# A change to a kernel

A Trainium2 kernel in raw Bass. Each change is traced through the code before it is run; then its result is given, and at the end why.

## The inputs

From the reference program:

~~~python
D_MODEL = 1024
BATCH = 1
SEQ = 512
DEPTH = 1
ATT_GROUPS = ((128, 1), (512, 4), (2048, 16))
ATT_HEADS_PER_GROUP = 4
ATT_HEADS = ATT_HEADS_PER_GROUP * len(ATT_GROUPS)
ATT_HEAD_DIM = 128
ATT_BLOCK = 128
ATT_W = ATT_HEADS * ATT_HEAD_DIM
ATT_OUT_W = ATT_HEADS_PER_GROUP * ATT_HEAD_DIM
RET_HEADS = 4
RET_QK_DIM = D_MODEL // RET_HEADS
RET_V_DIM = 2 * D_MODEL // RET_HEADS
RET_QK_W = RET_HEADS * RET_QK_DIM
RET_V_W = RET_HEADS * RET_V_DIM
RET_CHUNK = 128
D_FF = 4 * D_MODEL
IN_SPLITS = (ATT_W, ATT_W, ATT_W, RET_QK_W, RET_QK_W, RET_V_W, RET_V_W, D_MODEL, D_MODEL)
IN_W = sum(IN_SPLITS)
EPS = 1e-6
DEPTH_2 = 2
N_A_LAYERS = DEPTH_2 // 2
N_B_LAYERS = DEPTH_2 - N_A_LAYERS
EXPAND = 2
CONV_D = EXPAND * D_MODEL
CONV_WIDTH = 3
N_HEADS = 16
HEAD_DIM = D_MODEL // N_HEADS
N_KV_GROUPS = 4
HEADS_PER_GROUP = N_HEADS // N_KV_GROUPS
ATTN_D = N_HEADS * HEAD_DIM
KV_D = N_KV_GROUPS * HEAD_DIM
N_BRANCH = 3
N_KV_STREAMS = 6
ROT_DIM = HEAD_DIM // 4
N_LOCAL = 2
def setup_inputs(seed=0):
    out = dict(first_inputs(seed))
    for name, value in second_inputs(seed + 1).items():
        if name != "x":
            out[name + "_2"] = value
    return out
def setup_inputs(seed=0):
    import zlib
    import numpy as np
    out = dict(_drawn_inputs(seed))
    spreads = {}
    factors = {'norm1_g': 2.975,
     'q_norm_g': 8.0,
     'k_norm_g': 8.0,
     'ret_gn_g': 7.076,
     'ret_gn_b': 7.146,
     'norm2_g': 2.84,
     'a_norm_2': 21.392,
     'kv_norm_2': 64.0,
     'cmp_pos_k_2': 64.0,
     'cmp_w1_k_2': 27.696,
     'cmp_w2_k_2': 28.568,
     'cmp_pos_v_2': 124.109,
     'b_norm_2': 64.0,
     'final_norm_2': 162.093,
     'w_kv_2': 3.305,
     'cmp_w1_v_2': 8.0,
     'cmp_w2_v_2': 6.757,
     'b_w_in_2': 3.22,
     'b_w_out_2': 3.173}
    for name, (base, spread) in spreads.items():
        noise = np.random.default_rng([zlib.crc32(name.encode()), seed]).standard_normal(out[name].shape)
        drawn = base * np.exp(spread * noise) if base else spread * noise
        out[name] = jnp.asarray(drawn.astype(out[name].dtype))
    for name, factor in factors.items():
        out[name] = (out[name] * factor).astype(out[name].dtype)
    return out
~~~

## The kernel

This version passes the check below. Parts that the changes do not touch are left out, as marked.

~~~python
from contextlib import ExitStack
import numpy as np
import concourse.bass as bass
from concourse import mybir
F32 = mybir.dt.float32
F32R = mybir.dt.float32r
BF16 = mybir.dt.bfloat16
ALU = mybir.AluOpType
ACT = mybir.ActivationFunctionType
AX = mybir.AxisListType.X
S = 512
D = 1024
EPS = 1e-6
BIG = 1e30
NRAW = 3
# ... lines 16 to 19 left out
VECS = {}
_at = 0
for _name, _n in (("norm1_g", 8), ("norm2_g", 8), ("a_norm_2", 8), ("kv_norm_2", 8), ("b_norm_2", 8),
                  ("q_norm_g", 12), ("k_norm_g", 12), ("ret_gn_g", 16), ("ret_gn_b", 16), ("a_conv_w_2", 48),
                  ("cmp_pos_k_2", 32), ("cmp_pos_v_2", 32)):
# ... lines 25 to 27 left out
def constants():
# ... lines 29 to 66 left out
        cm.append(np.where(ok, 0, -BIG).astype(f))
        if qb == 0:
            keep = ok.astype(f)
# ... lines 70 to 98 stand in the diff
    names = [(*key, half) for half in range(2)]
    for half in range(2):
        chunk(names[half], matrix, r0 + half * 512, 4, c0, 512, kind)
    for b in range(4):
        TILES[(*key, b)] = (form, tuple(names), b, 512, 8, xs, freed)
def lay_out():
    for g in range(3):
        for part, off in (("q", 0), ("k", 1536), ("v", 3072)):
# ... lines 107 to 109 left out
        for part, off in (("rq", 4608), ("rk", 5632)):
# ... lines 111 to 139 left out
    for c in range(2):
        chunk(("pa", c), "w_proj_a", 0, 4, c * 512, 512)
        for j in range(4):
            col(("pa", c, j), ("pa", c), j * 128, 4, ("oa",), "out_d")
    for c in range(4):
        chunk(("wo", c), "w_out", 0, 8, c * 256, 256)
# ... lines 146 to 155 stand in the diff
    for c in range(8):
        for n, part in ((1, "c"), (2, "u"), (0, "b"), (3, "z")):
            chunk((part, c), "a_w_in_2", 0, 8, n * 2048 + c * 256, 256)
            for j in range(2):
                col((part, c, j), (part, c), j * 128, 8, ("x", 2), "out_d")
    for c in range(8):
        chunk(("ao", c), "a_w_out_2", 0, 16, c * 128, 128)
        col(("ao", c, 0), ("ao", c), 0, 16, ("cy",), "out_d")
    for part, n in (("ck", 0), ("cv", 1), ("ks", 2), ("kw", 4)):
# ... lines 165 to 168 left out
    for part in "kv":
# ... lines 170 to 173 left out
    for p in range(2):
        for c in range(2):
            chunk(("nq", p, c), "b_w_in_2", p, 8, c, 256, "heads")
            for ii in range(2):
                col(("nq", p, c * 2 + ii), ("nq", p, c), ii * 128, 8, ("x", 4), "out_a")
    for c in range(4):
        chunk(("nz", c), "b_w_in_2", 0, 8, 1072 + c * 256, 256)
        for j in range(2):
            col(("nz", c * 2 + j), ("nz", c), j * 128, 8, ("x", 4), "out_a")
    for c in range(2):
# ... lines 184 to 195 stand in the diff
    for x in range(_wide):
        _held[_next + x] = _c
    _next = (_next + _wide) % 4
# ... lines 199 to 228 stand in the diff
    out = []
    for new in AFTER.get(name, []):
        if new[0] == "seven":
            out.append(("part", *new[1:]))
        elif new in PIECES:
            out += [("w_piece", new, x) for x in range(4)]
        elif name not in LATE and new not in PIECED:
            out.append(("w", NTH[new]))
    return out
# ... lines 238 to 249 left out
    for half in range(2):
# ... lines 251 to 258 left out
def whole(*keys):
# ... lines 260 to 270 left out
    at = ROOT[s]
# ... lines 272 to 277 left out
def skewed(items):
    active, out = [], []
    items = list(items)
    while items or active:
# ... lines 282 to 289 left out
        for a in active:
            parts.append(a.pop(0))
            if a:
                left.append(a)
        active = started + left
        out.append(parts)
# ... lines 296 to 319 stand in the diff
def make_order():
    o = [("warm", i) for i in range(WARM[0])]
    for b in range(2):
# ... lines 323 to 333 left out
        for part in "qk":
# ... lines 335 to 338 left out
        at = len(main)
# ... lines 340 to 374 left out
    first, second = steps(("wo", 0, 0)), steps(("wo", 0, 1))
# ... lines 376 to 397 left out
    main += flat([steps(("nz", f)) for f in range(4)])
# ... lines 399 to 408 left out
    fill = [steps(("nz", f)) for f in range(4, 8)] + [steps_of("bo", 0, b, half) for b in range(3) for half in range(2)]
# ... lines 410 to 538 left out
    key = (name, c, b)
# ... lines 540 to 548 left out
for _p in range(2):
    for _qb in range(4):
        for _ip in range(0, 4, 4 if _qb == 0 else 2):
            for _n in range(2):
                _cnt = (4, 2, 1, 1)[_qb]
                _g = LAST_GROUP[_p, _qb] = (_p, _qb, _n, _ip)
                GROUPS[_g] = []
                FIRST_GROUP.setdefault((_p, _qb), _g)
                for _i in range(_ip, _ip + (4 if _qb == 0 else 2), _cnt):
                    GROUPS[_g].append(len(UNITS))
                    UNITS.append((_p, _qb, _n, _i, _cnt))
# ... lines 560 to 566 stand in the diff
        0: [('warm', 6), ('warm', 24), ('warm', 4), ('warm', 16), ('warm', 23), ('warm', 14), ('warm', 20), ('warm', 11), ('warm', 25), ('warm', 8), ('warm', 1), ('warm', 10), ('warm', 19), ('warm', 7), ('warm', 17), ('turn_x', 0, 0), ('warm', 3), ('warm', 2), ('warm', 21), ('warm', 15), ('warm', 9), ('warm', 26), ('warm', 0), ('warm', 12), ('turn_x', 1, 0), ('turn_x', 0, 1), ('warm', 27), ('warm', 13), ('warm', 5), ('warm', 18), ('warm', 22), ('turn_x', 1, 1)],
        5: [('turn_x', 2, 0)], 6: [('turn_x', 2, 1)], 16: [('turn_x', 2, 3)], 17: [('turn_x', 2, 2)],
        42: [('turn_qk', 'q', 0, 2)], 53: [('turn_qk', 'q', 0, 0)], 61: [('turn_qk', 'q', 0, 3)],
# ... lines 570 to 925 left out
    for (first, last), own in STRETCHES.items():
# ... lines 927 to 942 left out
        self.sems, self.at, self.count, self.newest = {}, {}, {}, None
# ... lines 944 to 947 left out
    def tell(self, name, *key, by=1):
        self.count[name] = self.count.get(name, 0) + by
        self.at[name, *key] = self.count[name]
        self.newest = name, self.count[name]
        return self.sem(name), by
    def told(self, name, *key):
        return self.sem(name), self.at[name, *key] if self.counted else 1
# ... lines 955 to 957 left out
        name, value = self.at["end", phase, engine] if self.counted else (next(iter(self.sems)), 1)
# ... lines 959 to 963 left out
    def wait_ge(self, sem, value):
        if self.passed.get(id(sem), 0) < value:
            self.passed[id(sem)] = value
            if self.e is not None:
                self.e.wait_ge(sem, value)
class Counted:
    def then_inc(self, sem, by):
        return self
# ... lines 972 to 976 left out
class Ring:
    def __init__(self, numbers, held):
        self.numbers, self.held, self.n, self.got = numbers, held, 0, {}
    def take(self, key, leaves):
        b = self.numbers[self.n % len(self.numbers)]
        self.n += 1
        self.got[key] = b
        before = self.held.get(b)
        self.held[b] = leaves
        return b, before
# ... lines 987 to 989 left out
def program(nc, ctx, a, out):
    S_ = Signals(nc, ctx)
    tell, told, ended = S_.tell, S_.told, S_.ended
# ... lines 993 to 1006 left out
    xl = sb("xl", [128, 8, S], F32R)
# ... lines 1008 to 1022 left out
    def v_(name, j=None):
        lo, hi = VECS[name]
# ... lines 1025 to 1031 left out
    with ExitStack() as top:
# ... lines 1033 to 1040 left out
        with ExitStack() as mid:
# ... lines 1042 to 1047 left out
            with ExitStack() as ph:
# ... lines 1049 to 1053 left out
                st = sb("st", [128, 4, 48], F32, ph)
# ... lines 1055 to 1068 left out
    with ExitStack() as ph:
        hh = sb("hh", [128, 16, S], F32R, ph)
        hl = sb("hl", [128, 16, S], F32R, ph)
# ... lines 1072 to 1125 left out
    gained = [tmp[2], tmp[3], tmp45[:, 0, :], tmp45[:, 1, :]]
    idb, cab = cb[:, 0:128], cb[:, 128:256]
    Ab = nqu[0][:, :, :].rearrange("p (a b) (c d) -> p a b c d", a=2, c=2)
# ... lines 1129 to 1134 stand in the diff
        if at < 4:
            where = 2 * k + at // 2, slice(at % 2 * 256, at % 2 * 256 + 256)
            return [t[:, where[0], where[1]] for t in (xh, xl)]
        return [t[:, k, (at - 4) * 256:(at - 3) * 256] for t in (xeh, xel)]
    def raw_half(name):
        at = SLOT[PLACE[name]]
        return raw[at // 2][:, at % 2 * 1024:at % 2 * 1024 + 1024]
    def split_half(name):
        at = WSLOT[name]
        return [t[at // 2][:, at % 2 * 1024:at % 2 * 1024 + 1024] for t in (wh, wl)]
    def shot_place(g, piece):
        return {"11": tmp[2 + g % 2], "21": tmp[g % 2], "22": tmp[4], "12": tmp[5]}[piece]
    def piece_before(f, g, piece):
        back = f * 4 + g - (2 if piece in ("11", "21") else 1)
        return (*divmod(back, 4), piece) if back >= 0 else None
    def two(ap):
        return ap.rearrange("p (t q) -> p t q", t=2)
# ... lines 1152 to 1154 left out
    def rs_half(piece):
        T = int(piece[1]) - 1
        return rs[:, T * 256:(T + 1) * 256].unsqueeze(1).broadcast_to([128, 2, 256])
    def h_pieces(f, k):
        return [("hl", f, k // 4, f"{k % 4 // 2 + 1}{T}") for T in (1, 2)]
    held = {}
    rings = {}
    def new_rings():
        held.clear()
# ... lines 1164 to 1171 stand in the diff
    last = {("bo", 1, b) for b in range(4)}
    def ring_of(key):
        return "main_n" if key in late else "main_k" if key in kv_late else "bo" if key in last else "main"
    def bank_of(ring, key):
        return banks[rings[ring].got[key]]
    def tile_bank(key):
        return bank_of(ring_of(key), key)
# ... lines 1179 to 1213 left out
    def xo(b, c=None):
        return oT[:, slice(0, 8) if c is None else slice(4 * c, 4 * c + 4), b * 128:(b + 1) * 128]
# ... lines 1216 to 1219 left out
        return list(GROUPS)[GROUP_AT[G] - 3] if GROUP_AT[G] >= 3 else None
    def x_event(s, k):
        return (("xT", 0, k), ("out_d", ("wo", k // 2, k % 2)), ("out_d", ("down", 1, k, 0)), ("out_d", ("ao", k, 0)))[s]
# ... lines 1223 to 1231 stand in the diff
        r, hi, lo = r[:, 0:m], hi[:, 0:m], lo[:, 0:m]
        if CHUNKS[n][6] == "heads":
            return [(r.rearrange("p (k f i c) -> p i k f c", k=8, f=2, i=2)[:, i],
                     *(t.rearrange("p (k i f c) -> p i k f c", k=8, f=2, i=2)[:, i] for t in (hi, lo)))
                    for i in range(2)]
        return [(r, hi, lo)]
    LAST_UNIT = {(x[0], x[1]): u for u, x in enumerate(UNITS)}
    LAST_P0 = max(u for u, x in enumerate(UNITS) if x[0] == 0)
    CMP = [(p, qb) for p in range(2) for qb in range(4)]
    def follow(engine, *parts):
        named = {f.__name__.rstrip("_"): f for f in parts}
        for what, *k in own_order(engine, named):
            named[what](*k)
# ... lines 1245 to 1251 left out
    def tensor(e):
# ... lines 1253 to 1275 left out
        def sum_squares(s):
            bank = take("ssq", ("ssq", s), ("root", s))
            w.wait_ge(*told("square", 0, "ones"))
            w.wait_ge(*told("sum_square", s, "lo"))
            e.matmul(bank[:, :], ones_r[:, :], rsl1[:, 0, :], start=True, stop=False)
            e.matmul(bank[:, :], ones_r[:, :], rsl1[:, 1, :], start=False, stop=True).then_inc(*tell("ssq", s))
        def mm(key, k):
            form, names, at, C, K, xs, freed = TILES[key]
# ... lines 1284 to 1289 left out
            elif name in PIECED:
                w.wait_ge(*told("lo", name, kk * CHUNKS[PLACE[name]][5] // 512))
            elif kk == 0 or name == SPLIT[0]:
                w.wait_ge(*told("lo", name))
# ... lines 1294 to 1296 left out
            if xs == ("x", 0):
                for b in range(4) if form == "col" else (at,):
                    w.wait_ge(*told("xl", 0, *x_part(b, k)))
# ... lines 1300 to 1305 left out
            W = CHUNKS[PLACE[name]][5]
            hi, lo = (t[j][:, kk * W:(kk + 1) * W] for t in (wh, wl))
            if form in ("row", "turned"):
# ... lines 1309 to 1311 left out
                else:
                    w.wait_ge(*told("xh", "turned", k))
                    w.wait_ge(*told("xl", "turned", k))
                    h, l = (t[:, at * 128:(at + 1) * 128] for t in (xht[:, k, :], turned_low(k)))
                trio = (h, hi), (h, lo), (l, hi)
            else:
                o = bank[0:C, :]
                hi, lo = hi[:, at:at + C], lo[:, at:at + C]
                trio = (hi, h), (hi, l), (lo, h)
            for n, (p, q) in enumerate(trio):
# ... lines 1322 to 1324 left out
            elif kk == kn - 1 and LAST[name] == key:
                m.then_inc(*tell("half", name))
        def seven(f, g, n):
# ... lines 1328 to 1337 stand in the diff
            for t in range(2):
                for k in range(4):
                    w.wait_ge(*(told("xl", 1, k + 4, "sums") if X_PART[n] > 3 else told("xl", 1, k + 4 * (X_PART[n] > 1))))
                    c = slice(k * 256 + t * 128, k * 256 + t * 128 + 128)
                    h, l = x_sum(n, k)
                    for x, (p, q) in enumerate(((hi, h), (hi, l), (lo, h))):
# ... lines 1344 to 1346 left out
            m.then_inc(*tell("tile", ("seven", f, g, n)))
# ... lines 1348 to 1509 left out
        def cmp_values(p, qb):
# ... lines 1511 to 1513 left out
            if (p, qb) != CMP[0]:
                w.wait_ge(*told("gathered_a", *CMP[CMP.index((p, qb)) - 1]))
# ... lines 1516 to 1518 left out
        def scores_n(u):
# ... lines 1520 to 1522 left out
            two = [take("scores_n", ("scores_n", u, f), ("exp_n", u, f)) for f in range(2)]
# ... lines 1524 to 1533 left out
        def masks_n(u):
            p, qb, n, i0, cnt = UNITS[u]
            N = (qb + 1) * 128
            for j in range(cnt):
                for f in range(2):
                    bank = bank_of("scores_n", ("scores_n", u, f))
                    m = e.matmul(bank[:, (j + 1) * N - 128:(j + 1) * N], idb, cab, start=False, stop=j == cnt - 1)
                    if j == cnt - 1:
                        m.then_inc(*tell("scores_n", u, f))
# ... lines 1543 to 1564 left out
        def end(phase):
            S_.close(phase, "pe")
# ... lines 1567 to 1569 left out
    def scalar(e):
# ... lines 1571 to 1576 left out
        def after(phase, *engines):
            for x in engines or ("pe", "act", "dve"):
                w.wait_ge(*ended(phase, x))
        e.dma_start(vec[:, 0:8], a["vecs"][:, 0:8]).then_inc(*tell("dec", "gain", by=16))
        w.wait_ge(*told("eps"))
        act(rs[:, 0:1], eps[:, 0:1], ACT.Sqrt)
        def w_(j):
            name = CHUNK_AT[j]
            n = PLACE[name]
            w.wait_ge(*told(f"raw{SLOT[n]}", n))
            for old in BEFORE.get(name, ()):
                w.wait_ge(*told(*chunk_read(old)))
            for r, hi, _ in split_views(name, raw[SLOT[n]], wh[WSLOT[name]], wl[WSLOT[name]]):
                m = e.copy(hi, r)
            m.then_inc(*tell("hi", name))
        def w_piece(name, x):
            n = PLACE[name]
            w.wait_ge(*told(f"raw{SLOT[n]}", n))
            for old in BEFORE.get(name, ()):
                w.wait_ge(*told(*chunk_read(old)))
# ... lines 1597 to 1622 stand in the diff
            w.wait_ge(*(told("st_out", f, g, c) if c == "12" else told("st_out", f, g, c, "relu")))
            act(t[:, :], t[:, :], ACT.Square).then_inc(*tell("up_sq", f, g, c))
            if f:
                w.wait_ge(*told("tile", ("down", 0, 7, 0)))
            else:
                after("mix")
            w.wait_ge(*told("up_sq", f, g, c))
            e.copy(h_part(hh, g, c), two(t[:, :])).then_inc(*tell("hh", f, g, c))
# ... lines 1631 to 1634 left out
        def x_norm(b):
# ... lines 1636 to 1640 left out
            act(xr[:, b, 1:2], xr[:, b, 0:1], ACT.Sqrt, bias=eps[:, 0:1], scale=1.0 / D).then_inc(*tell("sd", "x", b))
        def x_in(b, j):
# ... lines 1643 to 1653 left out
            if (b, j) == (2, 3):
                e.dma_start(dist[:, :], a["c_dist"]).then_inc(*tell("dist", by=16))
# ... lines 1656 to 1659 left out
        def x_again():
            after("ret")
            for b in range(4):
                e.dma_start(xa[:, b, :], a["x"][0, b * 128:(b + 1) * 128, :]).then_inc(*tell("dist", "x_again", b, by=16))
        def x_raw(k):
            w.wait_ge(*told("x_raw", k))
            w.wait_ge(*told("tile", ("v", 2, 3)))
            e.copy(xT[:, k, :], bank_of("aux", ("x_raw", k))[:, :]).then_inc(*tell("xT", 0, k))
        def sum_split(s):
            w.wait_ge(*told("sum_square", s, 7))
            w.wait_ge(*told("xl", s, 5))
            e.copy(rsl1[:, 0, :], tmp[5][:, :]).then_inc(*tell("square", s, "hi"))
        def square(s, k):
# ... lines 1673 to 1676 left out
            if k >= 3:
                w.wait_ge(*told("sum_square", s, k - 2))
# ... lines 1679 to 1681 left out
            elif s == 2:
                w.wait_ge(*told("sum_square", 1, 7))
                for c in ("11", "12", "21", "22"):
                    w.wait_ge(*told("hl", 1, 3, c))
                w.wait_ge(*told("hl", 1, 2, "21"))
# ... lines 1687 to 1689 left out
        def root(s):
            w.wait_ge(*told("ssq", s))
            if s == 2:
                w.wait_ge(*told("st_out", 1, 3, "21", "relu"))
            elif s == 3:
                w.wait_ge(*told("out_d", ("z", 7, 1)))
            act(rs[:, :], bank_of("ssq", ("ssq", s))[:, :], ACT.Sqrt, bias=eps[:, 0:1], scale=1.0 / D).then_inc(
# ... lines 1697 to 1748 left out
        def normed(H):
# ... lines 1750 to 1856 left out
        def down(f, k, _):
# ... lines 1858 to 1864 left out
        def z_gate(c, j):
# ... lines 1866 to 1986 left out
        def nz(f):
# ... lines 1988 to 2025 left out
        def end(phase):
            S_.close(phase, "act")
            if phase == "att":
                after("att")
                e.dma_start(dec[:, :], dec_v[:, 0, :]).then_inc(*tell("dec", 0, by=16))
# ... lines 2031 to 2035 left out
    def vector(e):
        w = Queue(e)
        def stt(o, x, s, y, op0, op1):
            return e.scalar_tensor_tensor(out=o, in0=x, scalar=s, in1=y, op0=op0, op1=op1)
# ... lines 2040 to 2079 left out
            e.tensor_copy(blocks(turned_low(k), 4), order(xl[:, k, :], 4)).then_inc(*tell("xl", "turned", k))
        def sum_split(s):
            w.wait_ge(*told("square", s, "hi"))
            e.tensor_tensor(rsl1[:, 1, :], tmp[5][:, :], rsl1[:, 0, :], ALU.subtract).then_inc(*tell("sum_square", s, "lo"))
# ... lines 2084 to 2090 left out
                e.tensor_tensor(tmp[5][:, :], tmp[5][:, :], tmp[k % 2][:, :], ALU.add).then_inc(*tell("sum_square", s, k))
# ... lines 2092 to 2184 left out
        def normed(H):
# ... lines 2186 to 2191 left out
        def mix_zero():
# ... lines 2193 to 2211 left out
        def mix_sum():
# ... lines 2213 to 2223 left out
        def mix_parts(g):
# ... lines 2225 to 2235 left out
        def mix_add(h):
# ... lines 2237 to 2241 left out
        def ret_qk(part, h, j):
            key = (part, h, j)
            hi, lo = ret_slot(part, j)
# ... lines 2245 to 2247 left out
        def rv(h, b):
            key = ("rv", h, b)
            hi, lo = ret_values(h)
# ... lines 2251 to 2267 left out
        def decay_parts(h, kb):
            w.wait_ge(*told("out_a", "decay", h, kb))
            decayed, low = ret_low(kb)
# ... lines 2271 to 2278 left out
        def ret_norm(h, qb):
# ... lines 2280 to 2283 left out
            e.tensor_scalar(ret_out(h)[:, qb, :], bank[:, :], b[:, 6:7], b[:, 9:10], ALU.subtract, ALU.mult).then_inc(
                *tell("oN", h, qb))
        def gated_ret(h, jj):
# ... lines 2287 to 2290 left out
            e.tensor_scalar(t2, bank_of("aux", ("gated_ret", h, jj))[:, :], v_("ret_gn_g", f), v_("ret_gn_b", f),
                            ALU.mult, ALU.add).then_inc(*tell("ret_gain", h, jj))
        def gated_mul(h, jj):
# ... lines 2294 to 2297 left out
        def gated_low(h, jj):
            w.wait_ge(*told("orh", h, jj))
            e.tensor_tensor(orl[:, jj, :], gated[:, jj, :], orh[:, jj, :], ALU.subtract).then_inc(*tell("orl", h, jj))
        def pb(h, c, j):
            if h:
# ... lines 2303 to 2305 left out
                e.tensor_tensor(yb[:, f, :], yb[:, f, :], tile_bank(key)[:, :], ALU.add).then_inc(*tell("out_d", key))
        def split_oa(h):
            w.wait_ge(*told("oah", h))
            e.tensor_tensor(oal[:, h, :], oa[:, h, :], oah[:, h, :], ALU.subtract).then_inc(*tell("oal", h))
# ... lines 2310 to 2314 left out
        def pa(c, j):
# ... lines 2316 to 2322 left out
            e.tensor_tensor(sg[:, :], sg[:, :], yb[:, f, :], ALU.add).then_inc(*tell("y", f))
        def pa_low(c, j):
            f = c * 4 + j
            w.wait_ge(*told("yh", f))
            e.tensor_tensor(yl[:, f, :], qk[f][:, :], yh[:, f, :], ALU.subtract).then_inc(*tell("yl", f))
        def add_x(key, k, s, gname):
# ... lines 2329 to 2333 left out
            elif key[1]:
                w.wait_ge(*told("out_d", ("down", 0, k, 0)))
            else:
                w.wait_ge(*told("square", 1, k))
            e.tensor_tensor(xT[:, k, :], xT[:, k, :], tile_bank(key)[:, :], ALU.add).then_inc(*tell("out_d", key))
# ... lines 2339 to 2342 left out
            if k >= 3:
                w.wait_ge(*told("xl", s, k - 3))
# ... lines 2345 to 2349 left out
        def low(s, k):
            if s == 1:
                t, v = tmp[2 + k % 3], between[:, k % 2, :]
                w.wait_ge(*told("xh", 1, k))
                if k < 4:
                    e.tensor_tensor(xl[:, 2 * k, 0:256], t[:, 0:256], xh[:, 2 * k, 0:256], ALU.subtract)
                    w.wait_ge(*told("xh", 1, k, "sums"))
                    e.tensor_tensor(xl[:, 2 * k, 256:512], v[:, 0:256], xh[:, 2 * k, 256:512], ALU.subtract).then_inc(
                        *tell("xl", 1, k))
                else:
                    e.tensor_tensor(xl[:, 2 * k - 7, :], t[:, :], xh[:, 2 * k - 7, :], ALU.subtract).then_inc(*tell("xl", 1, k))
                    w.wait_ge(*told("xh", 1, k, "sums"))
                    e.tensor_tensor(xel[:, k - 4, :], v[:, 0:768], xeh[:, k - 4, :], ALU.subtract).then_inc(*tell("xl", 1, k, "sums"))
                return
            w.wait_ge(*told("xh", s, k))
            e.tensor_tensor(xl[:, k, :], tmp[2 + k % 3][:, :], xh[:, k, :], ALU.subtract).then_inc(*tell("xl", s, k))
        def wo(c, j):
# ... lines 2367 to 2370 left out
            if k >= 2:
                w.wait_ge(*(told("xl", 1, k - 2, "sums") if k >= 6 else told("xl", 1, k - 2)))
            if k < 4:
                e.tensor_tensor(v[:, 0:256], t[:, 0:256], t[:, 256:512], ALU.subtract).then_inc(*tell("x_sum", k))
# ... lines 2375 to 2377 left out
            stt(v[:, 0:256], xT[:, k - 4, 256:512], v_("norm2_g", k - 4), t[:, 256:512], ALU.mult, ALU.subtract).then_inc(
# ... lines 2379 to 2381 left out
            stt(v[:, 256:512], xT[:, k - 4, 0:256], minus_g[:, k - 4:k - 3], v[:, 0:256], ALU.mult, ALU.add).then_inc(
                *tell("x_sum", k, "x_least"))
            w.wait_ge(*told("x_sum", k, "x_least"))
            e.tensor_tensor(v[:, 512:768], t[:, 0:256], v[:, 256:512], ALU.add).then_inc(*tell("x_sum", k))
        def down(f, k, _):
            add_x(("down", f, k, 0), k, 2, "a_norm_2" if f else None)
        def ao(k, _):
            add_x(("ao", k, 0), k, 3, "kv_norm_2")
        def part(f, g, n):
# ... lines 2391 to 2413 stand in the diff
                *tell("hl", f, g, c))
        def c_(c, j):
# ... lines 2416 to 2422 left out
        def u(c, j):
# ... lines 2424 to 2429 left out
            w.wait_ge(*(told("cyl", f - 4) if f >= 4 else told("xl", 2, 7)))
            e.tensor_scalar(t[:, :], p[:, 2:], v_("a_conv_w_2", 32 + f), None, ALU.mult).then_inc(*tell("conv", f, 0))
            w.wait_ge(*told("conv", f, 0))
            stt(t[:, :], p[:, 1:S + 1], v_("a_conv_w_2", 16 + f), t[:, :], ALU.mult, ALU.add).then_inc(*tell("conv", f, 1))
            w.wait_ge(*told("conv", f, 1))
            stt(t[:, :], p[:, 0:S], v_("a_conv_w_2", f), t[:, :], ALU.mult, ALU.add).then_inc(*tell("conv", f, 2))
# ... lines 2436 to 2443 left out
        def z(c, j):
# ... lines 2445 to 2447 left out
            w.wait_ge(*(told("cy", f - 2) if f >= 2 else told("ssq", 2)))
            e.tensor_tensor(t2[:, :], tile_bank(key)[:, :], rs[:, :], ALU.mult).then_inc(*tell("out_d", key))
        def z_gate(c, j):
# ... lines 2451 to 2455 left out
        def z_low(c, j):
            f = c * 2 + j
            w.wait_ge(*told("cyh", f))
            e.tensor_tensor(cyl[:, f, :], tmp[2 + f % 4][:, :], cyh[:, f, :], ALU.subtract).then_inc(*tell("cyl", f))
# ... lines 2460 to 2470 left out
        def place(part, p):
# ... lines 2472 to 2491 left out
        def key_in(n, p):
# ... lines 2493 to 2495 left out
            w.wait_ge(*(told("rope", "k", 0, p) if n else told("xl", 3, 7)))
            stt(t[:, :], tile_bank(key)[:, :], NSA_SCALE, rs[:, :], ALU.mult, ALU.mult).then_inc(*tell("out_d", key))
# ... lines 2498 to 2504 left out
        def rope_k(n, p):
# ... lines 2506 to 2515 left out
            e.tensor_tensor(ksf[:, n, p, :], ksf[:, n, p, :], t[:, :], ALU.add).then_inc(*tell("rope_done", "k", n, p))
# ... lines 2517 to 2559 left out
        def cmp_scores(p, qb):
# ... lines 2561 to 2575 left out
            e.tensor_tensor(sv, sv, wt[:, 0:8].unsqueeze(2).broadcast_to([128, 8, 32]), ALU.subtract).then_inc(
                *tell("cmp_mask", "sub", p, qb))
        def cmp_norm(p, qb):
# ... lines 2579 to 2586 left out
            e.tensor_reduce(wt[:, 8:16], sv, AX, ALU.add).then_inc(*tell("cmp_den", p, qb, 0))
# ... lines 2588 to 2599 left out
        def cmp_turn(p, qb):
            w.wait_ge(*told("pc_hi", p, qb))
            e.tensor_tensor(pcs[p][64:128, qb, :], bank_of("cmp_n", ("cmp_turn", p, qb))[0:64, :], pcs[p][0:64, qb, :],
                            ALU.subtract).then_inc(*tell("pc_lo", p, qb))
        def split_k(p):
            w.wait_ge(*told("split_hi", "k", p))
            e.tensor_tensor(ksT[:, :, p, :], ksf[:, :, p, :], k_hi(p), ALU.subtract).then_inc(*tell("split_lo", "k", p))
        def split_q(p, qb):
            c = slice(qb * 128, qb * 128 + 128)
            w.wait_ge(*told("split_hi", "q", p, qb))
            e.tensor_tensor(nqr[p][:, :, c], nqf[p][:, :, c], q_hi(p, qb), ALU.subtract).then_inc(*tell("split_lo", "q", p, qb))
        def exps_n(u, f):
# ... lines 2612 to 2615 left out
            w.wait_ge(*told("scores_n", u, f))
# ... lines 2617 to 2620 left out
            e.tensor_reduce(wt[:, c:c + cnt], bank_of("scores_n", ("scores_n", u, f))[:, 0:cnt * N].rearrange(
                "p (s k) -> p s k", s=cnt), AX, ALU.max, negate=True).then_inc(*tell("nmx_n", u, f))
# ... lines 2623 to 2661 left out
        def split_o(p, qb):
            c = slice(qb * 128, qb * 128 + 128)
            w.wait_ge(*told("zh", p, qb))
            e.tensor_tensor(xl[:, 4 * p:4 * p + 4, c], oT[:, 4 * p:4 * p + 4, c], xh[:, 4 * p:4 * p + 4, c],
                            ALU.subtract).then_inc(*tell("zl", p, qb))
        def bo(c, b):
# ... lines 2668 to 2671 left out
            e.tensor_tensor(o, o, tile_bank(key)[:, :].rearrange("p (j q) -> p j q", j=4), ALU.add).then_inc(
# ... lines 2673 to 2681 left out
        def bo_end(b):
            w.wait_ge(*told("rc", "fin", b))
            w.wait_ge(*told("fg"))
# ... lines 2685 to 2691 stand in the diff
               split_o, bo, bo_gain, bo_rc, bo_end, end)
    def pool(e):
        w = Queue(e)
        def rate(u):
# ... lines 2696 to 2699 left out
            for f in range(2):
                c, t = f * 8 + n * 4 + i0, probs_n[(2 * u + f) % 8]
                w.wait_ge(*told("exp_n", u, f))
                for j in range(cnt):
                    x = t[:, j * N:(j + 1) * N]
# ... lines 2705 to 2724 stand in the diff
            e.dma_start(xn[:, b, :], a["x"][0, b * 128:(b + 1) * 128, :]).then_inc(*tell(f"x{b}", by=16))
        load_x(0)
        e.dma_start(ident, a["c_base"][:, 0:128]).then_inc(*tell("base", by=16))
        load_x(1)
        for n, (name, matrix, r0, K, c0, C, kind) in enumerate(CHUNKS):
# ... lines 2730 to 2736 stand in the diff
                                rows_of(m, r0 + k * 128, K, c0, C)).then_inc(*tell("rest" if x else "first", by=16))
                for b in (2, 3):
# ... lines 2739 to 2747 stand in the diff
                                rows_of(m, r0, 4, c0 + f * 512, 256)).then_inc(*tell(f"raw{slot}", n, by=16))
            elif kind == "heads":
                for f in range(2):
                    e.dma_start(raw[slot][:, :].rearrange("p (k f c) -> p k f c", k=8, f=2)[:, :, f, :],
                                rows_of(m, 0, 8, r0 * 512 + f * 256 + c0 * 128, 128)).then_inc(
                        *tell(f"raw{slot}", n, by=16))
            else:
                e.dma_start(raw[slot][:, 0:K * C].rearrange("p (k c) -> p k c", k=K), rows_of(m, r0, K, c0, C)).then_inc(
                    *tell(f"raw{slot}", n, by=16))
        for b in range(4):
# ... lines 2758 to 2760 left out
            e.dma_start(xo(b), x_mid[b].rearrange("p (j q) -> p j q", j=8)).then_inc(*tell(f"x{b}", "back", by=16))
        for b in range(4):
            for c in range(2) if b < 3 else (1,):
                w.wait_ge(*(told("ssum", "fin", b) if c else told("out_a", "fin", b)))
                e.dma_start(out_of(b, c), rows_fin(b, c)).then_inc(*tell("out", b, c, by=16))
# ... lines 2766 to 2825 left out
~~~

## The check

Each version is built for the chip and then run in the instruction-level simulator with its race detector on. The run must end, and the outputs must be finite and agree with the reference within bounds. A version can fail by a data race, a semaphore race, a deadlock, NaN or inf, wrong values, a read of memory that it has not written, or a refusal by the build. The simulator fills memory that was never written with NaN and refuses most reads of bytes that still belong to an earlier tile.

## Change 1, to the kernel above

~~~diff
--- before.py
+++ after.py
@@ -70,29 +70,24 @@
     nsa = np.concatenate([cos, sin, causal] + cm + [keep], 1).astype(f)
     return {"c_base": base, "c_dist": dist, "c_dec": dec, "c_nsa": nsa}
 CHUNKS = []
-SPLIT = []
 TILES = {}
 ORDER = []
-SEVENS = [(0, 1), (1, 1), (0, 2), (0, 7), (0, 6), (1, 2), (0, 5), (1, 7), (0, 3), (0, 4),
-          (1, 6), (2, 1), (1, 5), (2, 2), (2, 7), (1, 3), (1, 4),
-          (2, 6), (3, 1), (2, 5), (3, 2), (3, 7), (3, 6), (2, 3), (3, 5), (2, 4), (3, 3), (3, 4)]
-SUM_OF = {1: ("A", 0), 7: ("A", 1), 6: ("A", 2), 3: ("A", 3), 5: ("B", 1), 2: ("C", 0), 4: ("D", 0)}
-PRODUCT_OF = {x: n for n, x in SUM_OF.items()}
-ADDED = {("A", 1): "B", ("A", 2): "D", ("A", 3): "C", ("B", 1): "D"}
+SEVENS = [(0, 1), (1, 1), (2, 1), (0, 2), (1, 2), (0, 7), (1, 7), (0, 6), (1, 6), (0, 5), (1, 5), (0, 3), (0, 4),
+          (1, 3), (1, 4), (3, 1), (2, 2), (3, 2), (2, 7), (3, 7), (2, 6), (3, 6), (2, 5), (3, 5), (2, 3), (2, 4),
+          (3, 3), (3, 4)]
+SUM_OF = {7: 0, 5: 1, 6: 2, 3: 3}
+MADE_OF = (((0, 0), (1, 0)), ((1, 0), (1, 1)), (1, (0, 0)), ((0, 1), 2))
+SUM_STEPS = [(q, n, step) for p in range(0, 8, 2)
+             for each in (((0, 0), (1, 0)), ((0, 1), (1, 1)), ((3, 0), (2, 0)), ((2, 1),), ((3, 1),))
+             for n, step in each for q in (p, p + 1)]
 INTO = {1: "12", 6: "12", 5: "12", 3: "12", 2: "11", 7: "21", 4: "21"}
-SHOT = {1: "11", 6: "21", 5: "22"}
+SHOT = {6: "21"}
 X_PART = {1: 0, 5: 1, 2: 2, 3: 3, 7: 4, 6: 5, 4: 6}
 PIECE_OF = {2: "11", 5: "22", 3: "12", 4: "21"}
-def quarter_use(g, x):
-    at = SEVENS.index
-    return at((g, 5)) - 3 if x == "B" else at((g, {"A": 1, "C": 2, "D": 4}[x]))
-QUARTER_LOADS = sorted(((x, g) for g in range(4) for x in "ABCD"), key=lambda y: quarter_use(y[1], y[0]))
 def rows_of(w, r0, K, c0, C):
     return w[r0:r0 + K * 128, c0:c0 + C].rearrange("(k p) c -> p k c", p=128)
 def chunk(name, matrix, r0, K, c0, C, kind="split"):
     CHUNKS.append((name, matrix, r0, K, c0, C, kind))
-    if kind not in ("whole", "quarter"):
-        SPLIT.append(name)
 def col(key, name, c0, K, xs, freed):
     TILES[key] = ("col", (name,), c0, 128, K, xs, freed)
 def rows(key, matrix, r0, c0, xs, freed, form="row", kind="split"):
@@ -146,10 +141,11 @@
         for j in range(2):
             col(("wo", c, j), ("wo", c), j * 128, 8, ("y",), "out_d")
     for f in range(2):
-        for x, g in QUARTER_LOADS:
-            chunk(("quarter", f, g, x), "w_up", 512 * (x in "CD"), 4, f * 2048 + g * 512 + 256 * (x in "BD"), 256,
-                  "quarter")
-        SPLIT.extend(("seven", f, g, n) for g, n in SEVENS)
+        for g, n in SEVENS:
+            if n in SUM_OF:
+                chunk(("seven", f, g, n), SUM_OF[n], f * 4 + g, 4, 0, 256, "sum")
+            else:
+                chunk(("seven", f, g, n), "w_up", 512 * (n != 1), 4, f * 2048 + g * 512 + 256 * (n == 4), 256, "quarter")
         for c in range(8):
             chunk(("down", f, c), "w_down", f * 2048, 16, c * 128, 128)
             col(("down", f, c, 0), ("down", f, c), 0, 16, ("h", f), "out_d")
@@ -184,12 +180,12 @@
         rows(("bo", c), "b_w_out_2", 0, c * 512, ("z",), "ss")
 lay_out()
 PLACE = {c[0]: n for n, c in enumerate(CHUNKS)}
-PLACE_IN_SPLIT = {name: n for n, name in enumerate(SPLIT)}
+SPLIT = [c[0] for c in CHUNKS if c[6] != "whole"]
 CHUNK_AT = [x for x in SPLIT if x[0] != "seven"]
 NTH = {name: j for j, name in enumerate(CHUNK_AT)}
 WSLOT, BEFORE, AFTER = {}, {}, {}
 _next, _held = 0, [None] * 4
-for _n, _c in enumerate(SPLIT):
+for _c in SPLIT:
     _wide = 1 if _c[0] == "seven" else 2
     WSLOT[_c] = _next // 2 if _wide == 2 else _next
     _old = {_held[_next + x] for x in range(_wide)} - {None}
@@ -199,30 +195,20 @@
     if _old:
         BEFORE[_c] = sorted(_old, key=SPLIT.index)
         AFTER.setdefault(BEFORE[_c][-1], []).append(_c)
-def last_use(name):
-    if name[0] == "quarter":
-        return PLACE_IN_SPLIT["seven", name[1], name[2], {"A": 3, "B": 5, "C": 2, "D": 4}[name[3]]]
-    return PLACE_IN_SPLIT.get(name, -1)
 SLOT, RAW_BEFORE = [], []
-_held = [None] * 6
-for _n, _c in enumerate(CHUNKS):
-    _busy = [-1 if x is None else last_use(x) for x in _held]
-    if _c[6] == "quarter":
-        SLOT.append(min(range(6), key=lambda x: _busy[x]))
-        _halves = [SLOT[-1]]
-    else:
-        if _c[0][0] == "down":
-            SLOT.append(min(range(3), key=lambda x: max(_busy[2 * x:2 * x + 2])))
-        else:
-            SLOT.append((SLOT[-1] + 1) % (2 if _c[0][0] in ("nz", "bo") else NRAW) if SLOT else 0)
-        _halves = [2 * SLOT[-1], 2 * SLOT[-1] + 1]
+_held, _next = [None] * 6, 0
+for _c in CHUNKS:
+    _next %= 4 if _c[0][0] in ("nz", "bo") else 6
+    _halves = [_next] if _c[0][0] == "seven" else [_next, _next + 1]
+    SLOT.append(_halves[0] if _c[0][0] == "seven" else _next // 2)
     RAW_BEFORE.append(sorted({_held[x] for x in _halves} - {None}, key=lambda x: PLACE[x]))
     for x in _halves:
         _held[x] = _c[0]
+    _next = _halves[-1] + 1
 LAST = {name: key for key, spec in TILES.items() for name in spec[1]}
 def chunk_read(name):
     if name[0] == "seven":
-        return ("tile", name)
+        return "tile", name
     key = LAST[name]
     return ("tile", key) if TILES[key][1][-1] == name else ("half", name)
 def after_chunk(name):
@@ -296,24 +282,20 @@
     return out
 def ret_qk_steps(h):
     return flat([steps((part, h, j)) for part in ("rq", "rk") for j in range(2)])
-def sum_ready(g, x, step):
-    at = SEVENS.index
-    return at((g, 5)) - 7 if x == "B" else at((g, PRODUCT_OF[x, step - 1])) - 3
 def sevens(f):
-    line = SEVENS
-    sums = sorted((sum_ready(g, x, step), g, x, step) for g in range(4) for x, step in ADDED)
     out, low = [], []
-    for i, (g, n) in enumerate(line):
-        while sums and (sums[0][0] <= i or i == len(line) - 1):
-            out.append(("sum_weights", f, *sums.pop(0)[1:]))
+    for i, (g, n) in enumerate(SEVENS):
         out.append(("seven", f, g, n))
         if f == 0 and i == ROOT[1]:
             out += [("sum_squares", 1), ("root", 1)]
         if n in SHOT:
             out.append(("shot", f, g, n))
         if n in PIECE_OF:
+            out.append(("piece_sum", f, g, PIECE_OF[n]))
+        out += after_chunk(("seven", f, g, n))
+        if n in PIECE_OF:
             out.append(("piece", f, g, PIECE_OF[n]))
-        out += after_chunk(("seven", f, g, n)) + low
+        out += low
         low = [("piece_low", f, g, PIECE_OF[n])] if n in PIECE_OF else []
     return out + low
 WARM = (18, 23, 28)
@@ -560,7 +542,6 @@
 GROUP_OF = {u: g for g, us in GROUPS.items() for u in us}
 GROUP_AT = {g: n for n, g in enumerate(GROUPS)}
 ORDER += flat([[t] + after_tile(*t) for t in make_order()])
-SUMS = [t[1:] for t in ORDER if t[0] == "sum_weights"]
 STRETCHES = {}
 STRETCHES['', 'att'] = {
     "tensor": {
@@ -1129,6 +1110,7 @@
     Fb = [t[:, :, :].rearrange("p (a b) (c d) -> p a b c d", a=2, c=2) for t in (nqu[1], nqf[1])]
     XS = {"x": (xh, xl, "xl"), "or": (orh, orl, "orl"), "oa": (oah, oal, "oal"), "y": (yh, yl, "yl"),
           "h": (hh, hl, "hl"), "cy": (cyh, cyl, "cyl"), "z": (xh, xl, "zl")}
+    sums = nc.dram_tensor("sums", (8, 4, 128, 1024), F32, kind="Internal").ap()
     minus_g = between[:, 0, 1020:1024]
     def x_sum(n, k):
         at = X_PART[n]
@@ -1164,8 +1146,8 @@
         rings.update(main=Ring((0, 1, 2, 3, 4), held), aux=Ring((5, 6, 7), held), ssq=Ring((7,), held),
                      x_in=Ring((4, 5, 6, 7), held), cmp_k=Ring((6, 7), held), cmp_v=Ring((4, 5), held),
                      aux_k=Ring((3, 4), held), main_k=Ring((0, 1, 2), held), cmp_n=Ring((5, 6, 7), held),
-                     scores_n=Ring((0, 1, 2, 6), held), turn_n=Ring((3, 4), held), st12=Ring((0, 1), held), st11=Ring((2, 3), held),
-                     st21=Ring((4, 5), held), acc=Ring((5,), held),
+                     scores_n=Ring((0, 1, 2, 6), held), turn_n=Ring((3, 4), held), st12=Ring((0, 1, 2), held), st11=Ring((3, 4), held),
+                     st21=Ring((5, 6), held), acc=Ring((5,), held),
                      main_n=Ring((7,), held), bo=Ring((0, 1, 2, 3), held))
     kv_late = {("gate",)} | {("nz", f) for f in range(4)} | {("nq", p, i) for p in range(2) for i in range(4)}
     late = {("nz", f) for f in range(4, 8)} | {("bo", 0, b) for b in range(4)}
@@ -1223,9 +1205,11 @@
     def x_part(b, k):
         return (b, k // 4) if b < 2 else (2, k // 2)
     def raw_free(old):
-        if old[0] == "quarter":
-            return ("lo", ("seven", old[1], old[2], {"A": 3, "B": 5, "C": 2, "D": 4}[old[3]]))
         return ("w1", *old[1:]) if old[0] == "w1" else ("lo", old, 3) if old in PIECED else ("lo", old)
+    def sum_of(q, n, step):
+        return f"sum{SUM_STEPS.index((q, n, step)) % 4}"
+    def sum_block(n, q):
+        return sums[q, n].rearrange("p (k c) -> p k c", k=4)
     def split_views(name, r, hi, lo):
         n = PLACE[name]
         m = CHUNKS[n][3] * CHUNKS[n][5]
@@ -1328,10 +1312,9 @@
             into = INTO[n]
             if n in (1, 2, 7):
                 take("st" + into, ("st", f, g, into), ("st_out", f, g, into))
-            elif n == 4:
-                w.wait_ge(*told("st_out", f, g, "22"))
             else:
-                w.wait_ge(*told("shot", f, g, {6: 1, 5: 6, 3: 5}[n]))
+                w.wait_ge(*{6: told("st_out", f, g, "11"), 5: told("shot", f, g, 6), 3: told("st_out", f, g, "22"),
+                            4: told("st_out", f, g, "22")}[n])
             bank = bank_of("st" + into, ("st", f, g, into))
             w.wait_ge(*told("lo", ("seven", f, g, n)))
             hi, lo = split_half(("seven", f, g, n))
@@ -1597,26 +1580,18 @@
             c = slice(x * 512, x * 512 + 512)
             e.copy(wh[WSLOT[name]][:, c], raw[SLOT[n]][:, c]).then_inc(*tell("hi", name, x))
         def part(f, g, n):
-            name, (x, step) = ("seven", f, g, n), SUM_OF[n]
-            if step:
-                w.wait_ge(*told(f"sum{SUMS.index((f, g, x, step)) % 3}", f, g, x, step))
-            else:
-                w.wait_ge(*told(f"half{SLOT[PLACE['quarter', f, g, x]]}", f, g, x))
+            name = "seven", f, g, n
+            w.wait_ge(*told(f"half{SLOT[PLACE[name]]}", name))
             for old in BEFORE[name]:
                 w.wait_ge(*told(*chunk_read(old)))
-            e.copy(split_half(name)[0], raw_half(("quarter", f, g, x))).then_inc(*tell("hi", name))
+            e.copy(split_half(name)[0], raw_half(name)).then_inc(*tell("hi", name))
         def shot(f, g, n):
             piece = SHOT[n]
             w.wait_ge(*told("tile", ("seven", f, g, n)))
             if piece_before(f, g, piece):
                 w.wait_ge(*told("hl", *piece_before(f, g, piece)))
-            elif piece == "11":
-                w.wait_ge(*told("xl", 1, 6 + g, "sums"))
-                w.wait_ge(*told("xl", 1, 6 + g))
-            elif piece == "21":
+            else:
                 w.wait_ge(*told("sum_square", 1, 7))
-            else:
-                w.wait_ge(*told("ssq", 1))
             e.copy(shot_place(g, piece)[:, :], bank_of("st12", ("st", f, g, "12"))[:, :]).then_inc(*tell("shot", f, g, n))
         def piece(f, g, c):
             t = shot_place(g, c)
@@ -2391,23 +2366,32 @@
             name = "seven", f, g, n
             w.wait_ge(*told("hi", name))
             hi, lo = split_half(name)
-            e.tensor_tensor(lo, raw_half(("quarter", f, g, SUM_OF[n][0])), hi, ALU.subtract).then_inc(*tell("lo", name))
-        def piece(f, g, c):
+            e.tensor_tensor(lo, raw_half(name), hi, ALU.subtract).then_inc(*tell("lo", name))
+        def piece_sum(f, g, c):
             t = shot_place(g, c)
+            n, into = {"12": (3, "12"), "11": (2, "11"), "22": (5, "21"), "21": (4, "21")}[c]
+            bank = bank_of("st" + into, ("st", f, g, into))[:, :]
+            w.wait_ge(*told("tile", ("seven", f, g, n)))
+            if c == "21":
+                w.wait_ge(*told("shot", f, g, 6))
+                e.tensor_tensor(t[:, :], bank, t[:, :], ALU.subtract).then_inc(*tell("st_out", f, g, c))
+            else:
+                if piece_before(f, g, c):
+                    w.wait_ge(*told("hl", *piece_before(f, g, c)))
+                elif c == "11":
+                    w.wait_ge(*told("xl", 1, 6 + g, "sums"))
+                elif c == "22":
+                    w.wait_ge(*told("ssq", 1))
+                if c != "12":
+                    other = bank_of("st12", ("st", f, g, "12"))[:, :]
+                    e.tensor_tensor(t[:, :], bank, other, ALU.add if c == "11" else ALU.subtract).then_inc(
+                        *tell("st_out", f, g, c))
             w.wait_ge(*told("rs", 1))
             if c == "12":
-                w.wait_ge(*told("tile", ("seven", f, g, 3)))
-                w.wait_ge(*(told("hl", *piece_before(f, g, c)) if f or g else told("ssq", 1)))
-                stt(two(t[:, :]), two(bank_of("st12", ("st", f, g, "12"))[:, :]), 0.0, rs_half(c), ALU.max,
-                    ALU.mult).then_inc(*tell("st_out", f, g, c))
-                return
-            n, into, op = {"11": (2, "11", ALU.add), "22": (7, "21", ALU.subtract), "21": (4, "21", ALU.subtract)}[c]
-            w.wait_ge(*told("tile", ("seven", f, g, n)))
-            w.wait_ge(*told("shot", f, g, {"11": 1, "22": 5, "21": 6}[c]))
-            e.tensor_tensor(t[:, :], bank_of("st" + into, ("st", f, g, into))[:, :], t[:, :], op).then_inc(
-                *tell("st_out", f, g, c))
-            w.wait_ge(*told("st_out", f, g, c))
-            stt(two(t[:, :]), two(t[:, :]), 0.0, rs_half(c), ALU.max, ALU.mult).then_inc(*tell("st_out", f, g, c, "relu"))
+                stt(two(t[:, :]), two(bank), 0.0, rs_half(c), ALU.max, ALU.mult).then_inc(*tell("st_out", f, g, c))
+            else:
+                w.wait_ge(*told("st_out", f, g, c))
+                stt(two(t[:, :]), two(t[:, :]), 0.0, rs_half(c), ALU.max, ALU.mult).then_inc(*tell("st_out", f, g, c, "relu"))
         def piece_low(f, g, c):
             w.wait_ge(*told("hh", f, g, c))
             e.tensor_tensor(h_part(hl, g, c), two(shot_place(g, c)[:, :]), h_part(hh, g, c), ALU.subtract).then_inc(
@@ -2685,7 +2669,7 @@
             stt(fin(b, 1), xo(b, 1), ss[:, b, 6:7], final_gains[1], ALU.mult, ALU.mult).then_inc(*tell("ssum", "fin", b))
         def end(phase):
             S_.close(phase, "dve")
-        follow("vector", normed, mix_zero, mix_sum, mix_parts, mix_add, ret_norm, gated_mul, gated_low, pa_low, low, part, piece, piece_low, z_gate, z_low, place, cmp_norm, exps_n,
+        follow("vector", normed, mix_zero, mix_sum, mix_parts, mix_add, ret_norm, gated_mul, gated_low, pa_low, low, part, piece_sum, piece_low, z_gate, z_low, place, cmp_norm, exps_n,
                x_gain, x_low, x_turn, w_part, w_piece, x_norm, sum_split, square, w_, root, norm, q, k_, norm_qk, turn_qk, scores, mix_log, mix_pick, mix, rq, rk, rv, decay, decay_parts, ret, gated_ret, pb, split_oa,
                gb, pa, wo, down, ao, c_, u, b_, z, nsa_consts, ck, cv, turn_rs, ks, kw, rope_k, hidden, compressed_k,
                compressed_v, gates, nq_, rope_q, cmp_scores, cmp_turn, split_k, split_q, rate, turn_n, gather, gate_o,
@@ -2705,20 +2689,25 @@
                     m = e.tensor_scalar(x, x, wt[:, 32 + c + j:33 + c + j],
                                         gts[:, qb, (p * 2 + f) * 4 + i0 + j, 1 + n:2 + n], ALU.mult, ALU.mult)
                 m.then_inc(*tell("rated", u, f))
-        def sum_weights(f, g, x, step):
-            name, more = ("quarter", f, g, x), CHUNKS[PLACE["quarter", f, g, ADDED[x, step]]]
-            n = SUMS.index((f, g, x, step))
-            if n >= 3:
-                w.wait_ge(*told(f"sum{n % 3}", *SUMS[n - 3]))
-            if (x, step - 1) in PRODUCT_OF:
-                w.wait_ge(*told("lo", ("seven", f, g, PRODUCT_OF[x, step - 1])))
+        def added(x, q):
+            return sum_block(x, q) if isinstance(x, int) else rows_of(a["w_up"], x[1] * 512, 4, q * 512 + x[0] * 256, 256)
+        def sum_weights(q, n, step):
+            j, other = SUM_STEPS.index((q, n, step)), MADE_OF[n][step]
+            if j >= 4:
+                w.wait_ge(*told(f"sum{j % 4}", *SUM_STEPS[j - 4]))
+            if step:
+                w.wait_ge(*told(sum_of(q, n, 0), q, n, 0))
+            if isinstance(other, int):
+                w.wait_ge(*told(sum_of(q, other, 1), q, other, 1))
+            if step:
+                e.dma_start(sum_block(n, q), added(other, q), accum_op=ALU.add).then_inc(
+                    *tell(sum_of(q, n, step), q, n, step, by=16))
             else:
-                w.wait_ge(*told(f"half{SLOT[PLACE[name]]}", f, g, x))
-            e.dma_start(raw_half(name).rearrange("p (k c) -> p k c", k=4), rows_of(a[more[1]], *more[2:6]),
-                        accum_op=ALU.add).then_inc(*tell(f"sum{n % 3}", f, g, x, step, by=16))
-        def end(phase):
-            return
-        follow("pool", sum_weights, rate, end)
+                e.dma_start(sum_block(n, q), added(other, q)).then_inc(*tell(sum_of(q, n, step), q, n, step, by=16))
+        w.wait_ge(*told("tile", ("q", 0, 3)))
+        for each in SUM_STEPS:
+            sum_weights(*each)
+        follow("pool", rate)
     def sync(e):
         w = Queue(e)
         def load_x(b):
@@ -2730,7 +2719,7 @@
             slot = SLOT[n]
             for old in RAW_BEFORE[n]:
                 w.wait_ge(*told(*raw_free(old)))
-            m = a[matrix]
+            m = None if kind == "sum" else a[matrix]
             if n == 0:
                 for x, (k, K) in enumerate(((0, 1), (1, 3))):
                     e.dma_start(raw[0][:, k * 512:(k + K) * 512].rearrange("p (k c) -> p k c", k=K),
@@ -2739,9 +2728,12 @@
                     load_x(b)
                 e.dma_start(vec[:, 8:], a["vecs"][:, 8:]).then_inc(*tell("vec", by=16))
                 e.dma_start(ones[:, :], a["c_base"][:, 128:256]).then_inc(*tell("vec", "ones", by=16))
+            elif kind == "sum":
+                w.wait_ge(*told(sum_of(r0, matrix, 1), r0, matrix, 1))
+                e.dma_start(raw_half(name), sums[r0, matrix]).then_inc(*tell(f"half{slot}", name, by=16))
             elif kind == "quarter":
                 e.dma_start(raw_half(name).rearrange("p (k c) -> p k c", k=K), rows_of(m, r0, K, c0, C)).then_inc(
-                    *tell(f"half{slot}", *name[1:], by=16))
+                    *tell(f"half{slot}", name, by=16))
             elif kind == "pair":
                 for f in range(2):
                     e.dma_start(raw[slot][:, :].rearrange("p (k f c) -> p k f c", k=4, f=2)[:, :, f, :],
~~~

### Trace

1. The diff, in order.
- Constants: `SEVENS` is reordered. `SUM_OF` is redefined, `MADE_OF` and `SUM_STEPS` are new, and `SHOT` keeps only `6: "21"`.
- `lay_out`: each product gets its own chunk, kind "sum" or "quarter".
- `SPLIT`, `SLOT`, `RAW_BEFORE`: rotation over six raw halves.
- `sevens`: `sum_weights` leaves the order, and `piece_sum` is split from `piece`.
- `sums`: an internal DRAM tensor (8, 4, 128, 1024).
- Rings: st12 on banks 0-2, st11 on 3-4, st21 on 5-6.
- `raw_free`, `sum_of`, `sum_block`: changed or new helpers.
- Tensor: the waits for products 6 and 3 change.
- Scalar: `part` and `shot` change.
- Vector: `part` and `piece_sum` change; `piece_sum` gains PSUM operands.
- Pool: 64 DRAM DMAs on `sum0` to `sum3`, and the no-op `end` is dropped.
- Sync: loads of sums into raw halves on `half{slot}`.

2. Are the weight sums the same? Before: 7 = A+B, 6 = A+B+D, 3 = A+B+D+C, 5 = B+D. In `added`, `x[1] * 512` is the row half and `x[0] * 256` the column half. Block 0 is (0,0)+(1,0) = A+B. Block 1 is (1,0)+(1,1) = B+D. Block 2 is block 1 + A. Block 3 is C + block 2. `SUM_OF` maps 7, 5, 6, 3 to 0, 1, 2, 3. Products 1, 2 and 4 load A, C and D through `512 * (n != 1)` and `256 * (n == 4)`. All seven agree.

3. Is the DRAM ordered? Each pair p gives 4+4+4+2+2 = 16 steps, 64 in all. First trips: j=0 (0,0,0), j=1 (1,0,0), j=2 (0,1,0), j=3 (1,1,0), j=4 (0,0,1). Step j=4 waits sum0 of j=0, which is also its own step 0. Step (0,2,0) is j=10 and reads block 1, finished by (0,1,1) at j=6; the `isinstance(other, int)` wait names it. Step (0,3,1) is j=14 and waits (0,2,1), j=12. The last, j=63, is (7,3,1): it waits j=59, its own step 0 at j=57, and (7,2,1) at j=61. The Trainium skill's DMA page asks for a full completion wait before an accumulate or a dependent read; each one has it. One DMA is in flight per semaphore, because `SUM_STEPS[j - 4]` is waited first. Sixteen increments of 16 end at 256.

4. Do shapes and engines fit? `sum_block` is [128, 4, 256], and so is `rows_of` with K=4 and C=256. The accumulating DMA is issued from GpSimd, the engine the DMA page requires. The sync load takes `sums[r0, matrix]`, 128 by 1024, into a raw half of 1024 columns, after `sum_of(r0, matrix, 1)`. Here r0 = f*4+g and `matrix` is the block number, so the keys match those told by Pool. These bytes are written before they are read.

5. Do the raw halves stay paired? Wide chunks advance by 2 and 28 sevens by 28, so `_next` is even at every wide chunk and `_next // 2` is exact. For nz and bo the modulus is 4: `_next` = 6 gives 2 and `_next` = 4 gives 0, inside raw[0:2]. Reuse of a seven's half waits `("lo", old)`, told by the vector `part`, whose subtract is the last read of the half. `half{slot}` is told with key `name` and waited with key `name`. Any hidden reuse of raw[2] cannot be traced.

6. Does the PE order deadlock on banks? Products (0,1), (1,1) and (2,1) take banks 0, 1, 2. (3,1) takes bank 0 again, waits `st_out` 12 of g=0, and stands after (0,3). st11: (2,2) reuses bank 3 after piece 11 of g=0. st21: (2,7) reuses bank 5 after (0,4). In f=1 the same pattern holds, with the ring position shifted (four takes on three banks). No take precedes the product that frees its bank.

7. Can DVE block itself on `told("rs", 1)`? The first `piece_sum` is at i=3, product (0,2). Before, the first `piece` was at i=2 and waited the same event. The value of `ROOT[1]` is left out, but a value above 2 would have stopped the earlier version; at 2 or less, root precedes the piece now as well. Not a deadlock.

8. Are partial sums read before being extended? Piece 11 needs st12 after product 1 only; product 6 now waits `st_out ... "11"`. Product 5 waits shot 6. Piece 22 needs st12 after product 5 and st21 after product 7; products 3 and 4 both wait `st_out ... "22"`. Piece 21 reads st21 after product 4 minus the shot of product 6. PE therefore never writes a bank while DVE or ACT reads it for these pieces.

9. Are the temporaries free? Piece 11 of g=0 writes tmp[2] after `xl 1 6 sums`. The dropped wait on `xl 1 6` concerned an earlier instruction on the same strict-FIFO engine, DVE. Does dropping the ssq wait from piece 12 of g=0 expose tmp[5]? It still waits `rs 1`, which follows root and hence ssq. Piece 22 of g=0 keeps its ssq wait. Shot 6 waits `sum_square 1 7` for tmp[0] and tmp[1].

10. Are the new vector operands legal? The added line is `e.tensor_tensor(t[:, :], bank, other, ALU.add if c == "11" else ALU.subtract)`. `bank` is `bank_of("st" + into, ...)`, PSUM bank 3 or 4 for piece 11 and 5 or 6 for piece 22. `other` is `bank_of("st12", ...)`, PSUM bank 0, 1 or 2. Both tensor inputs are in PSUM. The old code first copied st12 to SBUF with `shot` for products 1 and 5, so it had one PSUM input. The Trainium skill's PSUM page says a VectorE instruction may take at most one tensor input from PSUM; given two, the second reads as zeros with no error. Neither is a pointer scalar, and `tensor_tensor` is not among the excepted pairs.

11. The effect by that rule, for f=0, g=0: piece 11 becomes st11 alone, losing product 1, and piece 22 becomes st21 alone, losing products 1, 6 and 5. Two of four pieces are wrong in each of eight groups, before relu and square. No NaN arises; the values are finite and far from the reference. Piece 21 uses the SBUF shot and piece 12 a single bank, so both stay right.

12. Does dropping Pool's `end` matter? `own_order` is left out, so this cannot be settled from printed lines. `rate` itself is unchanged.

13. Weighing. Ordering, semaphores, DRAM sums, bank rings and raw halves all close. The one fault is the double PSUM operand in `piece_sum`, met on every schedule at the first piece 11. By the cited rule it runs without error and gives finite wrong values. A builder that checks the operand rule would refuse it first, and a simulator that does not model the rule would let it through; neither behaviour is printed. The forecast is wrong values.

Verdict before the run: it gives wrong values (chance of passing: 36 in 100).

### Result

The version was refused by the build.

~~~text
AssertionError: tensor_tensor: in0 and in1 cannot both be in PSUM; an instruction reads at most one non-scalar input from PSUM (copy one to SBUF first)
  line 2781, in _: vector(e)
  line 2672, in vector: follow("vector", normed, mix_zero, mix_sum, mix_parts, mix_add, ret_norm, gated_mul, gated_low, pa_low, low, part, piece_sum, piece_low, z_gate, z_low, place, cmp_norm, exps_n,
  line 1228, in follow: named[what](*k)
  line 2387, in piece_sum: e.tensor_tensor(t[:, :], bank, other, ALU.add if c == "11" else ALU.subtract).then_inc(
~~~

## Trying a fix

Step 10 found it: the refused call at line 2387 takes `bank` as `in0` and `other` as `in1`, both PSUM. A DVE copy into `t` suffices. Separately, adjacent (0, 5), (1, 5) and (2, 5), (3, 5) put `piece_sum` before the `piece_low` it awaits; `sevens` must emit that first.

~~~diff
--- before.py
+++ after.py
@@ -292,5 +292,6 @@
             out.append(("shot", f, g, n))
         if n in PIECE_OF:
-            out.append(("piece_sum", f, g, PIECE_OF[n]))
+            out += low + [("piece_sum", f, g, PIECE_OF[n])]
+            low = []
         out += after_chunk(("seven", f, g, n))
         if n in PIECE_OF:
@@ -2385,5 +2386,7 @@
                 if c != "12":
                     other = bank_of("st12", ("st", f, g, "12"))[:, :]
-                    e.tensor_tensor(t[:, :], bank, other, ALU.add if c == "11" else ALU.subtract).then_inc(
+                    e.tensor_copy(t[:, :], other).then_inc(*tell("st_out", f, g, c, "copied"))
+                    w.wait_ge(*told("st_out", f, g, c, "copied"))
+                    e.tensor_tensor(t[:, :], bank, t[:, :], ALU.add if c == "11" else ALU.subtract).then_inc(
                         *tell("st_out", f, g, c))
             w.wait_ge(*told("rs", 1))
~~~

The copy follows the waits that free `t`; its own `st_out` count orders the sum after it, and products 6, 3 and 4 still wait for that sum, so neither bank changes early. Emitting `piece_low` first lets DVE reach the `hl` count that piece 22 of groups 1 and 3 awaits. No semaphore or space is added. The left-out `own_order`, Pool's missing `end` and the DRAM accumulates remain risks, but likely hold. Chance of passing: 73 in 100.

The patched version was refused by the build.

~~~text
AssertionError: dma_start(accum_op=add): each DMA descriptor would accumulate 8192 source elements, over the DGE compute engine's limit of 2048 (NEURON_ISA_TPB_DMA_MAX_CCE_ELEMENT); on TRN2 such a descriptor aborts, hangs or returns wrong sums. Pass max_dma_last_dim=8192 (bytes) or smaller to split the rows.
  line 2785, in program: @block.gpsimd
  line 2787, in _: pool(e)
  line 2712, in pool: sum_weights(*each)
  line 2706, in sum_weights: e.dma_start(sum_block(n, q), added(other, q), accum_op=ALU.add).then_inc(
~~~

### A second try, on top of the first

The two-PSUM refusal of the first try is gone, so its cause held; a fault that it hid now shows, in Pool. Change 1 made `sum_weights` add a whole block in DRAM with `accum_op=ALU.add`. A block holds 128 × 1024 = 131072 elements, and the message's 8192 is one sixteenth of that. For `n` = 3, step 1, `MADE_OF` names block 2, so source and destination are both contiguous blocks, likely the merged case; the `w_up` sources come in runs of 256. The message's limit is 2048 source elements per descriptor. A repair must bound each descriptor. In F32, 8192 bytes is 2048 elements, so `max_dma_last_dim=8192` on the one accumulating call meets it. The copying call and the sync load carry no `accum_op` and need no such bound.

~~~diff
--- before.py
+++ after.py
@@ -2704,5 +2704,5 @@
                 w.wait_ge(*told(sum_of(q, other, 1), q, other, 1))
             if step:
-                e.dma_start(sum_block(n, q), added(other, q), accum_op=ALU.add).then_inc(
+                e.dma_start(sum_block(n, q), added(other, q), accum_op=ALU.add, max_dma_last_dim=8192).then_inc(
                     *tell(sum_of(q, n, step), q, n, step, by=16))
             else:
~~~

The bound cuts 131072 elements into 64 pieces of 2048, exactly the limit, while the runs of 256 stay below it. Values, semaphore counts and waits stay the same, and each element is still added once per DMA. What remains is the left-out splitting code, which must accept both access patterns, and whatever this refusal hid: `follow` on Pool without `end`, and the first run of the reordered sevens. Chance of passing: 73 in 100.

The patched version passed the check.

The run confirms the patched version in the simulator (it was not run on a chip). The patch cures both refusals and keeps the DRAM sums and the new order of the products. It gives up deferring `piece_low` past the next `piece_sum`, and the copies of `st12` to SBUF that change 1 took out for pieces 11 and 22 come back, on DVE with a wait. "must emit that first" guessed at the left-out `own_order`: no run tested that hunk alone. The merged case for `n` = 3 is likewise unproven. The printed lines show no further place with either refused fault.

## Why change 1 failed

The Trainium skill's PSUM page allows a VectorE instruction one tensor input from PSUM. In `piece_sum`, pieces 11 and 22 take both `bank` and `other` from PSUM. Before the change, `shot` put the `st12` products in SBUF first.

The second rule, on the skill's DMA page, caps an accumulate's element count. Before the change, each accumulate took `w_up` rows in short runs and ended in a raw half, so no source was a whole contiguous DRAM block.

On a chip. The build refuses this version, so no program exists and nothing reaches a chip.

The trace in hindsight. Step 10 reached the first cause, with the right line and banks. Step 13 chose the wrong result: "The forecast is wrong values", although the step itself says that neither behaviour is printed. This static operand rule is met when the instruction is built, before any values are computed, and the check lists a refusal by the build among the failures. The step wrote down refusal before values and then set it aside.

Step 4 checked the shape and the issuing engine of the accumulating DMA, but not how many elements one descriptor would carry. The run of the first try showed that fault, so "The one fault" in step 13 is false.

Step 7 overreaches: it says that a `ROOT[1]` above 2 "would have stopped the earlier version". The value and `own_order` are left out, so that was not shown. Step 13 also says that the ordering closes, and no step looked at the `hl` wait of piece 22 in the groups whose product 5 directly follows another's. In printed order, that wait stands ahead of the `piece_low` that tells it on the same queue. Unless `own_order` reorders them, the vector queue would block on itself. The patched version moved `piece_low`, so no run showed whether it would have. The recounts in step 3 (j=4, 10, 14, 63, and 256 per semaphore) hold.

To carry over. When a change feeds a PSUM bank into a VectorE instruction with two tensor inputs, check where the other tensor input lives. If both are in PSUM, rank a refusal by the build ahead of wrong values. For every accumulating DMA, count the source elements per descriptor too, above all where long contiguous runs meet.
